# A change to a kernel

A Trainium2 kernel in raw Bass. Each change is traced through the code before it is run; then its result is given, and at the end why.

## The inputs

From the reference program:

~~~python
D_MODEL = 1024
BATCH = 1
SEQ = 256
DEPTH = 2
GRID_W = 64
CTX_LEN = 256
N_MIXERS = 2
N_A = (DEPTH + 1) // 2
N_B = DEPTH // 2
MLA_HEADS = 8
QK_NOPE = 128
QK_ROPE = 64
V_DIM = 128
QK_DIM = QK_NOPE + QK_ROPE
Q_LORA = 384
KV_LORA = 256
ROPE_THETA = 10000.0
Q_BLOCK = 128
GM_CHUNK = 128
GM_GROUPS = 8
GM_HALF = 2 * D_MODEL
GM_GROUP_DIM = GM_HALF // GM_GROUPS
FFN_HIDDEN = 4 * D_MODEL
N_MOD = 6
EPS = 1e-6
REL_BUCKETS = 32
REL_MAX_EXACT = 16
REL_MAX_DIST = 128
ATTN_HEADS = 8
GLA_HEADS = 4
GLA_DK = 64
GLA_DV = 128
GLA_RANK = 16
GLA_TAU = 16.0
GLA_CHUNK = 64
SWA_HEADS = ATTN_HEADS
SWA_KV_HEADS = 2
SWA_DH = 64
SWA_WINDOW = 128
MOBA_HEADS = ATTN_HEADS
MOBA_KV_HEADS = 2
MOBA_DH = 128
MOBA_BLOCK = 256
MOBA_TOPK = 3
MOBA_Q_CHUNK = 32
A_WIDTH = GLA_HEADS * GLA_DV
B_WIDTH = SWA_HEADS * SWA_DH
C_WIDTH = MOBA_HEADS * MOBA_DH
EVEN_WIDTH = A_WIDTH + B_WIDTH
EVEN_COLS = 2832
ODD_SPLITS = (C_WIDTH, MOBA_KV_HEADS * MOBA_DH, MOBA_KV_HEADS * MOBA_DH, C_WIDTH)
def setup_inputs(seed=0):
    out = dict(first_inputs(seed))
    for name, value in second_inputs(seed + 1).items():
        if name != "x":
            out[name + "_2"] = value
    return out
def setup_inputs(seed=0):
    import zlib
    import numpy as np
    out = dict(_drawn_inputs(seed))
    spreads = {}
    factors = {'ctx': 2.887,
     'norm_mix_g': 2.79,
     'mla_q_a_norm': 8.0,
     'mla_kv_a_norm': 8.0,
     'mla_q_norm': 8.0,
     'mla_k_norm': 8.0,
     'gm_ln_g': 4.91,
     'gm_ln_b': 8.0,
     'gm_bs': 4.926,
     'norm_gain_2': 3.822,
     'final_gain_2': 2.902,
     'rel_bias_2': 3.108,
     'gla_b_up_2': 3.451,
     'gla_norm_gain_2': 8.0,
     'swa_sinks_2': 8.0}
    for name, (base, spread) in spreads.items():
        noise = np.random.default_rng([zlib.crc32(name.encode()), seed]).standard_normal(out[name].shape)
        drawn = base * np.exp(spread * noise) if base else spread * noise
        out[name] = __import__('jax').numpy.asarray(drawn.astype(out[name].dtype))
    for name, factor in factors.items():
        out[name] = (out[name] * factor).astype(out[name].dtype)
    return out
~~~

## The kernel

This version passes the check below. Parts that the changes do not touch are left out, as marked.

~~~python
import numpy as np
from contextlib import ExitStack
import concourse.bass as bass
from concourse import mybir
P = 128
D = 1024
KT = D // P
S = 256
CTX = 256
SC = S + CTX
H = 8
Q_LORA, KV_LORA, ROPE = 384, 256, 64
# ... lines 13 to 15 left out
RING = 4
# ... lines 17 to 22 left out
ADA_MODS = 10
STAGES = [
    ("q_a", [1] * 3), ("kv_a", [1] * 3), ("q_b", [2] * 6), ("kv_b_k", [4] * 2), ("kv_b_v", [4] * 2),
    ("mla_out", [1] * 8),
# ... lines 27 to 34 stand in the diff
    def __init__(self):
        self.chunk0, self.group0 = {}, {}
        self.after_chunk, self.after_group = [], []
        steps = 0
        for name, ends in STAGES:
            self.chunk0[name] = len(self.after_chunk)
            self.group0[name] = len(self.after_group)
# ... lines 42 to 46 left out
SPLITS = [
    ("mla_in", 16), ("cq", 3), ("ckv", 4), ("mla_o", 8),
    ("ffn0_hid", 32), ("gm_in", 8), ("gm_s", 16), ("ffn1_hid", 32), ("even_o", 8), ("odd_o", 8),
]
def written(i):
# ... lines 52 to 58 stand in the diff
    banks = []
    for name, ends in STAGES:
        for g in range(sum(ends)):
            n = count.group0[name] + g
            if name in FOUR_BANKS:
                banks.append((n - count.group0[FOUR_BANKS[name]] + 2) % 4)
# ... lines 65 to 91 left out
def build_program(nc, vecs, consts, gm_rows, rel_ext, x_in, ctx_in, ada, weights,
# ... lines 93 to 96 left out
    count, split0 = Count(), split_base()
    chunk0, group0 = count.chunk0, count.group0
# ... lines 99 to 104 left out
    with hold:
        def sb(name, shape, dt=fp32, stack=hold):
            return stack.enter_context(nc.sbuf_tensor(name, shape, dt))
        def sem(name):
            return hold.enter_context(nc.semaphore(name))
# ... lines 110 to 124 left out
        scaled = sb("scaled", [P, 2, S + 2])
        rstd_tok = sb("rstd_tok", [P, 4])
        tile_f32 = sb("tile_f32", [P, 4, S])
        sq = sb("sq", [P, KT, S])
# ... lines 129 to 158 left out
        late = hold.enter_context(ExitStack())
# ... lines 160 to 168 left out
        with ExitStack() as gm:
# ... lines 170 to 173 left out
            ws = sb("ws", [P, 8, P], fp32, gm)
            mix_bias = sb("mix_bias", [P, GM // P // 2, P], fp32, gm)
            ln_stats = sb("ln_stats", [P, 2, 4, 6], fp32, gm)
# ... lines 177 to 184 stand in the diff
            z, zl = z_state[:, 0:2, :], z_state[:, 2:4, :]
            state = z_state[:, 0:3, :].rearrange("p n (t d) -> p n t d", t=2)
            cum = sb("cum", [P, 2, S], fp32, even)
# ... lines 188 to 193 stand in the diff
            decay = sb("decay", [P, 2, 2, 4], fp32, even)
            kl_tok = sb("kl_tok", [P, 2, 2, P], fp32, even)
            av = sb("av", [P, 2, 512], fp32, even)
            att = sb("att", [P, H, P], fp32, even)
            bq = sb("bq", [P, 4, S], fp32, even)
            bk = sb("bk", [P, S], fp32, even)
            bv = sb("bv", [P, S], fp32, even)
            bv_tok = sb("bv_tok", [P, 2, P], fp32, even)
            gate = sb("gate", [P, H, S], fp32, even)
# ... lines 203 to 208 stand in the diff
            oe_lo = sb("oe_lo", [P, KT, S], fp32r, even)
        with ExitStack() as odd:
            cq_o = sb("cq_o", [P, H, S], fp32, odd)
# ... lines 212 to 220 left out
        bank = [hold.enter_context(nc.psum_tensor(f"bank{i}", [P, 512], fp32)) for i in range(8)]
# ... lines 222 to 232 left out
        ident = const[:, 0:P]
# ... lines 234 to 236 left out
        def one_column(j):
            return const[:, P + 7 - j:P + 15 - j]
        small_in, x_in_sem, ctx_in_sem, rope_in = sem("small_in"), sem("x_loaded"), sem("ctx_loaded"), sem("rope_in")
        table_in, gm_in, masks_in = sem("table_in"), sem("gm_in"), sem("masks_in")
        raw_in = [sem(f"raw_in{i}") for i in range(RING)]
        ada_in = [sem(f"ada_in{i}") for i in range(RING)]
        weight_hi, weight_lo, matmul_steps = sem("weight_hi"), sem("weight_lo"), sem("matmul_steps")
        evacuated = sem("evacuated")
        split_src, split_hi, split_lo = sem("split_src"), sem("split_hi"), sem("split_lo")
        hid_squared = sem("hid_squared")
        silu_ready, first_used, rows_ready, first_cols = (
            sem(n) for n in ("silu_ready", "first_used", "first_rows_ready", "first_cols"))
        ada_used, ada_added, silu_spread, silu_row_ready = (
            sem(n) for n in ("ada_used", "ada_added", "silu_spread", "silu_row_ready"))
        setup = sem("setup")
        squared, square_sums, sums_ready, std_ready = (
            sem(n) for n in ("squared", "square_sums", "sums_ready", "std_ready"))
# ... lines 254 to 259 stand in the diff
        q_squared, q_sums, q_sums_read, q_sum_added, q_std, q_ready = (
            sem(n) for n in ("q_squared", "q_sums", "q_sums_read", "q_sum_added", "q_std", "q_ready"))
        pe_gained, rotated, k_squared, k_sums, k_std, k_rstd, k_spread, k_ready = (
            sem(n) for n in ("rope_gained", "rotated", "k_squared", "k_sums", "k_std", "k_rstd",
                             "k_spread", "k_ready"))
        class Attention:
            def __init__(self, name):
                (self.scores, self.logits, self.negmax, self.probs, self.normed, self.turned,
                 self.turned_read, self.values) = (
                    sem(f"{name}_{n}") for n in ("scores", "logits", "negmax", "probs", "normed",
                                                 "turned", "turned_read", "values"))
        latent, window, blocks = Attention("latent"), Attention("window"), Attention("blocks")
        table_sums, table_out, table_stored, table_skewed, bias_turned, bias_ready = (
            sem(n) for n in ("table_sums", "table_out", "table_stored", "table_skewed",
                             "bias_turned", "bias_ready"))
        ln_counted, ln_var, ln_std, v_normed, ws_sums, ws_sum_ready, mixed = (
            sem(n) for n in ("ln_counted", "ln_var", "ln_std", "v_normed", "ws_sums", "ws_sum_ready", "mixed"))
        g_z, g_z_ready, g_ln, g_cum, g_last, g_exp, g_factors, g_turned, g_tok = (
            sem("gla_" + n) for n in ("z", "z_ready", "ln", "cum", "last", "exp", "factors",
                                      "k_turned", "k_tok"))
        g_kv, g_state, g_att, g_att_ready, g_o, g_squared, g_sums, g_std, g_rstd, g_spread = (
            sem("gla_" + n) for n in ("kv", "state", "att", "att_ready", "o", "o_squared",
                                      "o_sums", "o_std", "o_rstd", "o_spread"))
        v_turned, v_tok, att_zero = sem("v_turned"), sem("v_tok"), sem("att_zero")
        out_ready, out_written = sem("out_ready"), sem("out_written")
# ... lines 285 to 289 left out
        def _(sp):
            def load_weights(c, it=None):
                slot = c % RING
                if it is not None or c >= RING:
                    sp.wait_ge(weight_lo, at(c - RING + 1, it, 8))
                row = c if it is None else ds(c + it * 8, 1)
                src = weights[row] if it is None else weights[row].rearrange("o p n -> (o p) n")
                sp.dma_start(raw[:, slot, :], src).then_inc(raw_in[slot], 16)
            def load_ada(a, it=None):
                slot = a % RING
# ... lines 300 to 305 left out
                sp.dma_start(ada_raw[:, slot, :], src).then_inc(ada_in[slot], 16)
# ... lines 307 to 326 left out
            sp.wait_ge(latent.values, H)
# ... lines 328 to 357 left out
        def _(pe):
# ... lines 359 to 364 left out
            def weight(c, col, width):
                slot = c % RING
                return w_hi[:, slot, col:col + width], w_lo[:, slot, col:col + width]
            def project(name, k_tiles, a, width=S, tiles=KT, locals_=None, it=None, per=0, a_wait=None,
                        a_sem=split_lo, banks=2):
                c0, n0 = chunk0[name], group0[name]
                for i in (range(len(dict(STAGES)[name])) if locals_ is None else locals_):
                    pe.wait_ge(weight_lo, at(c0 + i + 1, it, 8))
                    for t in range(tiles):
# ... lines 374 to 379 left out
                        dst = bank[n % 2] if banks == 2 else bank[(g + 2) % 4]
# ... lines 381 to 385 left out
            def late(name, a, groups, ks=range(KT), a_wait=None, a_sem=split_lo):
                for g in groups:
                    n, c = group0[name] + g, chunk0[name] + g
                    if ks[0] == 0:
                        pe.wait_ge(weight_lo, c + 1)
                        if bank_free[n]:
                            pe.wait_ge(evacuated, bank_free[n])
                    for k in ks:
                        if a_wait is not None:
                            pe.wait_ge(a_sem, a_wait(k))
                        last = split_product(bank[bank_of[n]][:, 0:S], weight(c, k * P, P), a(k), k == 0, k == KT - 1)
                    if ks[-1] == KT - 1:
                        last.then_inc(matmul_steps, 1)
# ... lines 399 to 483 left out
            def query_sums(i):
                pe.wait_ge(q_squared, i + 1)
                n, col, sel = (1, i, ones[:, 0:1]) if i < H else (2, H + 2 * (i - H), const[:, P + 16:P + 18])
                for qt in range(2):
                    at_ = qt * 2 * H + col
# ... lines 489 to 613 left out
            with pe.Fori(0, 2) as it:
                for b in range(2):
                    n = group0["gm_v"] + 2 * b
                    project_tokens("gm_v", range(4 * b, 4 * b + 4), (3 - 2 * b - 1, 3 - 2 * b), normed, 2, 512,
                                   it=it, groups=(at(n - 2, it, 4), at(n - 2, it, 4)),
                                   a_wait=(lambda k: split0["gm_in"] + k + 1) if b == 0 else None)
# ... lines 620 to 627 left out
            for t in range(GM // P):
                if t >= 2:
                    pe.wait_ge(split_src, written(split0["gm_s"] + t - 2))
# ... lines 631 to 634 left out
            with pe.Fori(0, 2) as it:
                run(project("gm_out", 16, lambda k: (s_hi[:, k, :], s_lo[:, k, :]), locals_=range(8),
                            it=it, per=4, a_wait=lambda k: split0["gm_s"] + k + 1))
# ... lines 638 to 645 left out
            def turn(att_, u, src):
                pe.wait_ge(att_.normed, u + 1)
                if u >= 2:
                    pe.wait_ge(att_.turned_read, u - 1)
# ... lines 650 to 653 left out
            def values(att_, heads, h, turned, part, slot, bank_free):
                pe.wait_ge(att_.turned_read, 2 * h + 2)
                pe.wait_ge(split_src, written(bank_free - 1))
# ... lines 657 to 661 left out
                last.then_inc(att_.values, 1)
# ... lines 663 to 671 left out
            def beat_turn(att_, b, probs):
                if b >= 1:
                    pe.wait_ge(att_.turned_read, 2 * b)
                for u in (2 * b, 2 * b + 1):
                    pe.wait_ge(att_.normed, u + 1)
                    for kt in range(u % 2 + 1):
                        last = pe.transpose(bank[6][:, (u % 2 + kt) * P:(u % 2 + kt + 1) * P],
                                            probs[:, u % 2, kt * P:(kt + 1) * P], ident)
                    last.then_inc(att_.turned, 1)
            def beat_values(att_, heads, h, turned, part, paired, i0):
# ... lines 682 to 688 stand in the diff
                        last = pe.matmul(bank[2][part(h), qt * P:(qt + 1) * P], v(kt),
                                         turned[:, (2 * h + qt) % 4, kt, :], start=kt == 0, stop=kt == qt)
                last.then_inc(att_.values, 1)
            def beat(att_, heads, b, probs, turned, part, paired, i0):
# ... lines 693 to 703 left out
            def raw_start(name, stage_in, number, part):
                wait = {"a_wait": lambda k: RAW[stage_in] + k + 1, "a_sem": raw_lo}
                late(name, act, [0], **wait)
                sum_squares(number, by_token=True)
                turn_biases(part)
            def window_beat(b):
                beat(window, window_heads, b, prob, prob_t, pair, True, split0["even_o"])
            raw_start("even_s", "even_in", 4, 2)
            late("even_s", act, range(1, 4))
            pe.wait_ge(evacuated, group0["even_s"] + 2)
            for tt in range(2):
# ... lines 715 to 721 stand in the diff
                    pe.wait_ge(bias_ready, 6)
                    pe.wait_ge(v_tok, 1)
                    pe.wait_ge(evacuated, group0["even_a"])
                if g == 1:
# ... lines 726 to 740 stand in the diff
                    pe.wait_ge(g_factors, 1)
                    for tt in range(2):
                        for p_ in range(2):
                            last = pe.transpose(bank[3][:, (2 * tt + p_) * P:(2 * tt + p_ + 1) * P],
                                                kl[:, p_, tt * P:(tt + 1) * P], ident)
                    last.then_inc(g_turned, 1)
                    pe.wait_ge(window.logits, 2 * H)
                    for tt in range(2):
                        for h in range(4):
                            at_ = (2 * tt + h // 2) * P
# ... lines 751 to 753 left out
                if g == 1:
                    pe.wait_ge(g_tok, 1)
                    for n in range(3):
                        rows = slice((n % 2) * 64, (n % 2 + 1) * 64)
                        for h in range(4):
                            at_ = (n // 2) * S + (h // 2) * P
                            last = pe.matmul(bank[3 if n == 1 else 7][pair(h), at_:at_ + P],
# ... lines 761 to 767 stand in the diff
                        for tt in range(2):
                            tok = slice((h // 2) * S + tt * P, (h // 2) * S + (tt + 1) * P)
                            last = pe.matmul(bank[4 + h % 2][:, tok], av[:, tt, h * P:(h + 1) * P],
                                             att[:, (h % 2) * 4 + 2 * tt + h // 2, :], start=True, stop=False)
                            for n in (2 * tt, 2 * tt + 1):
                                if n > 0:
                                    at_ = (h // 2) * S + n * 64
                                    last = pe.matmul(bank[4 + h % 2][:, at_:at_ + 64],
                                                     state[pair(h), n - 1, h // 2, :],
# ... lines 777 to 801 stand in the diff
            def block_heads(h):
                return cq_o[:, h, :], ck_o[:, h // 4, :], lambda kt: cv_o[:, kt, (h // 4) * P:(h // 4 + 1) * P]
            def block_beat(b):
                beat(blocks, block_heads, b, prob_o, prob_t_o, lambda h: slice(0, P), False, split0["odd_o"])
            def block_values(h):
                beat_values(blocks, block_heads, h, prob_t_o, lambda h: slice(0, P), False, split0["odd_o"])
# ... lines 808 to 818 left out
            for g in range(8):
                late("odd_q", act, [g])
                if g > 0:
                    pe.wait_ge(evacuated, group0["odd_q"] + g)
                    block_beat(g - 1)
            pe.wait_ge(evacuated, group0["odd_q"] + 8)
            beat_scores(blocks, block_heads, 7)
            late("odd_out", odd_o, range(2), range(4), a_wait=odd_o_wait)
# ... lines 827 to 829 left out
            late("odd_out", odd_o, range(2), range(4, 5), a_wait=odd_o_wait)
# ... lines 831 to 833 left out
            late("odd_out", odd_o, range(4), range(5, 6), a_wait=odd_o_wait)
            block_values(7)
            late("odd_out", odd_o, range(4), range(6, 7), a_wait=odd_o_wait)
            late("odd_out", odd_o, range(4), range(7, 8), a_wait=odd_o_wait)
# ... lines 838 to 840 left out
        def _(act):
            def convert(c, it=None, per=0):
                if c >= n_chunks:
                    return
                slot = c % RING
                act.wait_ge(raw_in[slot], at(16 * (1 + c // RING), it, 32))
                if c >= RING:
                    act.wait_ge(matmul_steps, at(after_chunk[c - RING], it, per))
                act.activation(w_hi[:, slot, :], raw[:, slot, :], ACT.Copy).then_inc(weight_hi, 1)
            def split(i, hi):
                act.wait_ge(split_src, written(i))
                act.activation(hi, tile_f32[:, i % 4, :], ACT.Copy).then_inc(split_hi, 1)
            def evacuate(name, g, dst, func=ACT.Copy, scale=1.0, width=S, it=None, groups=0, steps=0,
                         bank_=None, square=None):
                n = group0[name] + g
                src = bank[n % 2 if bank_ is None else bank_][:, 0:width]
                act.wait_ge(matmul_steps, at(after_group[n], it, steps))
                if square is not None:
                    act.activation(square, src, ACT.Square)
                act.activation(dst, src, func, scale=scale).then_inc(evacuated, 1)
            def root(dst, src, n, wait, value, done):
                act.wait_ge(wait, value)
                act.activation(dst, src, ACT.Sqrt, scale=1.0 / n, bias=eps[0:dst.shape[0], :]).then_inc(done, 1)
            def raw_tile(name, k, g, it=None, groups=0):
                act.wait_ge(evacuated, at(group0[name] + k + 1, it, groups))
                o = slice(k, k + 1) if it is None else ds(it * groups + k, 1)
                act.activation(act_hi[:, o, 0:S], x[:, o, :], ACT.Copy, scale=g(o)).then_inc(raw_hi, 1)
            def square_residual(name, k, it=None, groups=0):
                act.wait_ge(evacuated, at(group0[name] + k + 1, it, groups))
                o = slice(k, k + 1) if it is None else ds(it * groups + k, 1)
                act.activation(sq[:, o, :], x[:, o, :], ACT.Square).then_inc(squared, 1)
# ... lines 872 to 1004 left out
            def ffn(stage, norm_number, shift, g_, after_norm):
# ... lines 1006 to 1008 left out
                with act.Fori(0, 4) as it:
                    for g in range(8):
# ... lines 1011 to 1015 left out
                        act.wait_ge(evacuated, at(n + 1, it, 8))
                        act.activation(relu[:, g % 2, :], scaled[:, g % 2, 0:S], ACT.Relu,
                                       bias=scaled[:, g % 2, S:S + 1]).then_inc(relu_ready, 1)
                        act.wait_ge(relu_ready, at(r + 3, it, 8))
                        act.activation(hid_hi[:, ds(it * 8 + g, 1), :], relu[:, g % 2, :],
                                       ACT.Square).then_inc(split_hi, 1)
# ... lines 1022 to 1039 left out
            for g in range(8):
                act.wait_ge(evacuated, group0["gm_u0"] + g + 1)
                act.activation(u_gm[:, g, :], scaled[:, g % 2, 0:S], ACT.Gelu,
                               bias=scaled[:, g % 2, S:S + 1]).then_inc(gated, 1)
# ... lines 1044 to 1076 left out
            bias_part(2)
            for g in range(6):
                convert(chunk0["even_s"] + g + 4)
                if g == 4:
# ... lines 1081 to 1094 stand in the diff
                if g == 2:
                    act.wait_ge(g_z_ready, 2)
                    act.activation(zl, z, ACT.Abs).then_inc(act_own, 1)
                    act.wait_ge(act_own, 1)
# ... lines 1099 to 1106 left out
            for j in range(4):
                convert(chunk0["even_av"] + j + 4)
                window_beat(5 + j)
                if j == 0:
                    for t in range(2):
                        for n in range(4):
                            tok = slice(n * 64, (n + 1) * 64)
                            ins = act.activation(e_last[:, t, tok], cum[:, t, tok], ACT.Exp, scale=-1.0 / TAU,
                                                 bias=decay[:, 0, t, n:n + 1])
                    ins.then_inc(g_exp, 1)
            act.wait_ge(tok_scale, 1)
            act.wait_ge(evacuated, group0["even_av"])
# ... lines 1119 to 1139 stand in the diff
            norm(5, by_token=True)
            bias_part(3)
            for g in range(8):
                act.wait_ge(evacuated, group0["odd_g"] + g + 1)
                act.activation(gate_o[:, g, :], gate_o[:, g, :], ACT.Silu).then_inc(gated, 1)
                convert(chunk0["odd_g"] + g + 4)
            for g in range(2):
                convert(chunk0["odd_k"] + g + 4)
            convert(chunk0["odd_v"] + 4)
            act.wait_ge(tok_scale, 2)
            act.wait_ge(evacuated, group0["odd_v"])
# ... lines 1151 to 1168 left out
        def _(dve):
# ... lines 1170 to 1174 left out
            def convert(c, it=None):
                if c >= n_chunks:
                    return
                slot = c % RING
                dve.wait_ge(weight_hi, at(c + 1, it, 8))
                dve.tensor_tensor(w_lo[:, slot, :], raw[:, slot, :], w_hi[:, slot, :].bitcast(fp32),
                                  ALU.subtract).then_inc(weight_lo, 1)
# ... lines 1182 to 1189 left out
            def modulate_loop(a, it=None):
                q = a % 4
                dve.wait_ge(ada_in[q], at(16 * ((ADA_FIRST + a) // RING + 1), it, 16))
                dve.tensor_tensor_reduce(ada_raw[:, q, :], ada_raw[:, q, :], silu_row[:], 1.0, 0.0,
                                         ALU.mult, ALU.add, ada_col[:, q:q + 1]).then_inc(ada_used, 1)
                if q == 3:
                    dve.wait_ge(ada_used, at(a + 1, it, 4))
                    lo = vec_at["ada_b0"][0] + 2 * KT + a - 3
                    dst, bias_ = ((mods_flat[:, a - 3:a + 1], vec[:, lo:lo + 4]) if it is None
                                  else (mods_flat[:, ds(it * 4 + a - 3, 4)], vec[:, ds(it * 4 + lo, 4)]))
                    dve.tensor_tensor(dst, ada_col[:], bias_, ALU.add).then_inc(ada_added, 1)
# ... lines 1201 to 1203 left out
            def gain_of(i, scale, g):
                dve.scalar_tensor_tensor(gain[:, i, :], scale, 1.0, g, ALU.add, ALU.mult).then_inc(gains, 1)
                dve.wait_ge(gains, i + 1)
            def normed_tile(i, src, g, rs, shift=None):
                if i >= 4:
                    dve.wait_ge(split_lo, i - 3)
                dst = tile_f32[:, i % 4, :]
# ... lines 1211 to 1214 left out
                ins.then_inc(split_src, 1)
# ... lines 1216 to 1223 left out
            def evacuate(name, g, dst, rows=P, width=S, it=None, groups=0):
                n = group0[name] + g
                dve.wait_ge(matmul_steps, at(after_group[n], it, groups))
                dve.tensor_tensor(dst, bank[bank_of[n] if name[0] in "eo" else (g + 2) % 4][0:rows, 0:width],
                                  rstd[0:rows, 0:width], ALU.mult).then_inc(evacuated, 1)
# ... lines 1229 to 1241 left out
            def residual(name, g, gate=None, it=None, groups=0, steps=0):
# ... lines 1243 to 1245 left out
                if it is None:
                    dst, src = x[:, g, :], bank[bank_of[n]][:, 0:S]
                else:
                    dst, src = x[:, ds(it * groups + g, 1), :], bank[n % 2][:, 0:S].unsqueeze(1)
# ... lines 1250 to 1419 left out
            with dve.Fori(0, 2) as it:
                for j in range(8):
# ... lines 1422 to 1424 left out
                    if j % 4 == 3:
                        b = j // 4
                        for tt in range(2):
                            dve.wait_ge(evacuated, at(group0["gm_v"] + 2 * b + tt + 1, it, 4))
# ... lines 1429 to 1435 left out
            for tt in range(2):
                dve.wait_ge(ln_std, tt + 1)
                then(dve.reciprocal(ln_mv[:, tt, 3:4], ln_mv[:, tt, 2:3]))
                dve.tensor_scalar(v_gm[:, tt, :], v_gm[:, tt, :], ln_mv[:, tt, 0:1], ln_mv[:, tt, 3:4],
                                  ALU.subtract, ALU.mult).then_inc(v_normed, 1)
# ... lines 1441 to 1450 left out
            dve.wait_ge(evacuated, group0["gm_out"])
            for t in range(GM // P):
                i = split0["gm_s"] + t
                dst = tile_f32[:, i % 4, :].rearrange("p (n q) -> p n q", n=2)
# ... lines 1455 to 1459 left out
                dve.tensor_tensor(tile_f32[:, i % 4, :], tile_f32[:, i % 4, :], u_gm[:, t, :],
                                  ALU.mult).then_inc(split_src, 1)
# ... lines 1462 to 1471 left out
            def beat_logits(a, logits_, sinks, scale, bias_of, b):
                for qt in range(2):
# ... lines 1474 to 1477 left out
                    dve.scalar_tensor_tensor(logits_[:, qt, 0:w], bank[4 + b % 2][:, qt * P:qt * P + w], scale,
                                             bias[:, bias_of(b), S - w:S], ALU.mult, ALU.add).then_inc(a.logits, 1)
                    dve.wait_ge(a.logits, u + 1)
                    then(dve.reduce_max(small[:, 48 + u:49 + u], logits_[:, qt, 0:w], AX.X))
                    if sinks:
                        dve.tensor_scalar(small[:, u:u + 1], small[:, 48 + u:49 + u], V("sinks", bias_of(b), 1), -1.0,
                                          ALU.max, ALU.mult).then_inc(a.negmax, 1)
                    else:
                        dve.tensor_scalar(small[:, u:u + 1], small[:, 48 + u:49 + u], -1.0, None,
                                          ALU.mult).then_inc(a.negmax, 1)
# ... lines 1488 to 1490 left out
            def beat_tile(a, slot, heads_done, i0, gates):
                dve.wait_ge(a.values, heads_done)
                if slot >= 4 or i0 + slot >= 4:
                    dve.wait_ge(split_lo, i0 + slot - 3)
                dve.tensor_tensor(tile_f32[:, (i0 + slot) % 4, :], bank[2][:, 0:S],
                                  gates[:, slot, :], ALU.mult).then_inc(split_src, 1)
# ... lines 1497 to 1505 stand in the diff
            def window_rest(b):
# ... lines 1507 to 1515 stand in the diff
                window_rest(g)
                if g == 1:
                    dve.wait_ge(g_z, 2)
# ... lines 1519 to 1521 left out
                if g == 3:
# ... lines 1523 to 1526 left out
                    dve.tensor_scalar(decay[:, 0], cum[:].rearrange("p a (n c) -> p a n c", n=4)[:, :, :, 63],
                                      1.0 / TAU, None, ALU.mult).then_inc(g_last, 1)
            for j in range(4):
                window_logits(5 + j)
                convert(chunk0["even_av"] + j + 4)
                window_rest(5 + j)
                if j == 1:
                    dve.wait_ge(g_exp, 1)
                    dve.scalar_tensor_tensor(qe[:], aq[:], 0.125, e_pos[:], ALU.mult, ALU.mult)
                    dve.tensor_tensor(ke[:], ak[:], e_neg[:], ALU.mult)
# ... lines 1537 to 1547 stand in the diff
                    for p_ in range(2):
                        dve.copy_predicated(att[:, 4 * p_:4 * p_ + 4, :],
                                            causal.unsqueeze(1).to_broadcast([P, 4, P]),
                                            bank[4 + p_][:].rearrange("p (h c) -> p h c", h=4)).then_inc(g_att_ready, 1)
                if g == 1:
                    dve.wait_ge(g_kv, 3)
                    for n in range(3):
# ... lines 1555 to 1557 left out
                        else:
                            dve.wait_ge(g_state, n)
                            dve.scalar_tensor_tensor(state[:, n, 0, :], state[:, n - 1, 0, :],
                                                     decay[:, 1, 0, n:n + 1], kv[:, 0, :], ALU.mult, ALU.add)
# ... lines 1562 to 1570 stand in the diff
                dve.wait_ge(g_spread, 4 * (h // 2) + 4)
                then(dve.scalar_tensor_tensor(o_gla[:, h % 2, :], gate[:, h, :], V("gla_gain"),
                                              bank[6 if h < 2 else 2][:, (h % 2) * S:(h % 2 + 1) * S],
                                              ALU.mult, ALU.mult))
                dve.tensor_tensor(tile_f32[:, i % 4, :], bank[4 + h % 2][:, (h // 2) * S:(h // 2 + 1) * S],
                                  o_gla[:, h % 2, :], ALU.mult).then_inc(split_src, 1)
            output_projection("even_out", RAW["odd_in"], vec_column("norm_gain_2", KT))
# ... lines 1578 to 1588 left out
                    beat_logits(blocks, logit_o, False, P ** -0.5, lambda h: H + h, b)
            def block_rest(b):
                if b < H:
                    beat_probs(blocks, prob_o, False, b)
                if b >= 2:
                    beat_tile(blocks, b - 2, b - 1, split0["odd_o"], gate_o)
            dve.wait_ge(gated, 8 + 8)
            for g in range(8):
                if g == 0:
                    dve.wait_ge(evacuated, group0["odd_q"])
                evacuate("odd_q", g, cq_o[:, g, :])
                if g > 0:
                    block_logits(g - 1)
# ... lines 1602 to 1611 left out
            for k in range(KT):
                dve.scalar_tensor_tensor(result[:, k, :], x[:, k, :], V("final_gain", k, 1), rstd[:, 0:S],
                                         ALU.mult, ALU.mult).then_inc(out_ready, 1)
        @block.gpsimd
        def _(pool):
            def split(i, hi, lo):
                pool.wait_ge(split_hi, i + 1)
                pool.tensor_tensor(lo, tile_f32[:, i % 4, :], hi.bitcast(fp32), ALU.subtract).then_inc(split_lo, 1)
# ... lines 1620 to 1639 left out
            for i in range(12):
                pool.wait_ge(evacuated, group0["q_b"] + i + 1)
# ... lines 1642 to 1644 left out
                pool.tensor_tensor(sq[:, i % 8, :], q, q, ALU.mult).then_inc(q_squared, 1)
# ... lines 1646 to 1650 left out
            for h in range(H):
                pool.wait_ge(evacuated, group0["kv_b_k"] + h + 1)
                if h >= 4:
                    pool.wait_ge(k_sums, h - 3)
                pool.tensor_tensor(sq_k(h), kn[:, h, :], kn[:, h, :], ALU.mult).then_inc(k_squared, 1)
            split_output("mla_o", om_hi, om_lo)
            sum_squares(1)
            def ffn(stage, norm):
                with pool.Fori(0, 4) as it:
                    for g in range(8):
                        i = split0[stage + "_hid"] + g
                        pool.wait_ge(relu_ready, at(32 * (stage == "ffn1") + g + 3, it, 8))
                        pool.tensor_tensor(tile_f32[:, i % 4, :], relu[:, g % 2, :], relu[:, g % 2, :],
                                           ALU.mult).then_inc(hid_squared, 1)
# ... lines 1665 to 1671 left out
            for k in range(KT):
                split(split0["gm_in"] + k, s_hi[:, k, :], s_lo[:, k, :])
            pool.dma_start(ws[:], gm_ws).then_inc(gm_in, 16)
            pool.dma_start(sq[:, 4:8, :].rearrange("p a b -> p (a b)"), gm_rows.partition_broadcast(P)).then_inc(gm_in, 16)
            for t in range(GM // P):
                split(split0["gm_s"] + t, s_hi[:, t, :], s_lo[:, t, :])
# ... lines 1678 to 1686 stand in the diff
            sum_squares(6)
def constants():
    const = np.zeros((P, P + 18), np.float32)
# ... lines 1690 to 1695 left out
    row, col = (tok // 64).astype(np.float32), (tok % 64).astype(np.float32)
# ... lines 1697 to 1726 left out
def chunks_of(w):
    t = tiles(w)
    n, p, k, _ = t.shape
    flat = t.transpose(0, 2, 1, 3).reshape(n * k, P, P)
    per = 6 if k == 3 else 8
    flat = flat.reshape(n * k // per, per, P, P).transpose(0, 2, 1, 3).reshape(-1, P, per * P)
    return np.concatenate([flat, np.zeros((flat.shape[0], P, CW - per * P), w.dtype)], -1)
def chunks_by_token(w, width):
    k, per, n = w.shape[0] // P, CW // width, w.shape[1] // width
    return w.reshape(k // per, per, P, n, width).transpose(3, 0, 2, 1, 4).reshape(-1, P, CW)
def kernel(**inputs):
# ... lines 1738 to 1764 left out
    aq, ak, av, down, a_gate, bq, bk, bv, b_gate = np.split(
        w_e, np.cumsum([256, 256, 512, 16, 512, 512, 128, 128]), 1)
    def paired(w):
        return w.reshape(-1, 2, 4, 64).transpose(0, 2, 1, 3).reshape(-1, 512)
    w_out_e = a["w_out_even_2"][0]
    w_out_e = np.concatenate([paired(w_out_e[512:].T).T, w_out_e[:512]], 0)
    down = np.concatenate([down, np.zeros((D, P - 16), down.dtype)], 1)
    cq, ck, cv, c_gate = np.split(w_o, np.cumsum([1024, 256, 256]), 1)
    gm_in = a["gm_w_in"][0]
    weights = np.concatenate([
        chunks_of(a["mla_wq_a"][0]), chunks_of(wkv_a), chunks_of(wq_b),
        chunks_of(np.ascontiguousarray(wkv_b[:, :, 0]).reshape(KV_LORA, -1)),
        chunks_by_token(np.ascontiguousarray(wkv_b[:, :, 1]).reshape(KV_LORA, -1), 512),
        chunks_of(a["mla_wo"][0]),
# ... lines 1779 to 1786 stand in the diff
    assert weights.shape == (Count().chunks, P, CW), weights.shape
    ada = a["ada_w"].reshape(2, KT, P, 6, CW)
    ada_chunks = [ada[0, k, :, m] for m in range(2) for k in range(KT)]
# ... lines 1790 to 1813 left out
~~~

## The check

Each version is built for the chip and then run in the instruction-level simulator with its race detector on. The run must end, and the outputs must be finite and agree with the reference within bounds. A version can fail by a data race, a semaphore race, a deadlock, NaN or inf, wrong values, a read of memory that it has not written, or a refusal by the build. The simulator fills memory that was never written with NaN and refuses most reads of bytes that still belong to an earlier tile.

## Change 1, to the kernel above

~~~diff
--- before.py
+++ after.py
@@ -27,8 +27,8 @@
     ("ffn0_up", [1] * 32), ("ffn0_down", [0, 0, 0, 1] * 8),
     ("gm_u0", [1] * 8), ("gm_v", [0, 0, 0, 2] * 4), ("gm_u1", [1] * 8), ("gm_out", [0, 1] * 8),
     ("ffn1_up", [1] * 32), ("ffn1_down", [0, 0, 0, 1] * 8),
-    ("even_s", [1] * 6), ("even_bg", [1] * 4), ("even_a", [1] * 5), ("even_av", [0, 0, 0, 2]),
-    ("even_ag", [1] * 4), ("even_out", [1] * 8),
+    ("even_s", [1] * 6), ("even_a", [1] * 5), ("even_av", [0, 0, 0, 2]),
+    ("even_g", [1] * 8), ("even_out", [1] * 8),
     ("odd_g", [1] * 8), ("odd_k", [1] * 2), ("odd_v", [0, 2]), ("odd_q", [1] * 8), ("odd_out", [1] * 8),
 ]
 class Count:
@@ -52,7 +52,7 @@
     base = split_base()
     return i + 1 - sum(32 for name in ("ffn0_hid", "ffn1_hid") if i > base[name])
 RAW = {name: 8 * i for i, name in enumerate(["ffn0_in", "gm_in", "ffn1_in", "even_in", "odd_in"])}
-FOUR_BANKS = {'even_s': 'even_s', 'even_bg': 'even_s', 'odd_g': 'odd_g', 'odd_k': 'odd_g'}
+FOUR_BANKS = {'even_s': 'even_s', 'odd_g': 'odd_g', 'odd_k': 'odd_g'}
 TOKEN_BANKS = {'even_av': (3, 7), 'odd_v': (3, 7)}
 OUT_BANKS = ('even_out', 'odd_out')
 def banks_of_groups(count):
@@ -177,8 +177,6 @@
             ln_mv = sb("ln_mv", [P, 2, 4], fp32, gm)
         with ExitStack() as even:
             masks = sb("masks", [P, 2 * S + P], fp32, even)
-            down = sb("down", [16, S], fp32, even)
-            w_up = sb("w_up", [16, S], fp32, even)
             aq = sb("aq", [P, 2, S], fp32, even)
             ak = sb("ak", [P, 2, S], fp32, even)
             z_state = sb("z_state", [P, 4, S], fp32, even)
@@ -188,6 +186,7 @@
             e_pos = sb("e_pos", [P, 2, S], fp32, even)
             e_neg = sb("e_neg", [P, 2, S], fp32, even)
             e_last = sb("e_last", [P, 2, S], fp32, even)
+            down, w_up = e_last[0:16, 0, :], e_last[0:16, 1, :]
             qe = sb("qe", [P, 2, S], fp32, even)
             ke = sb("ke", [P, 2, S], fp32, even)
             kl = sb("kl", [P, 2, S], fp32, even)
@@ -203,6 +202,8 @@
             rms_gla = sb("rms_gla", [H, P], fp32, even)
             o_gla = e_last
             logit = sb("logit", [P, 2, S], fp32, even)
+            late_held = sb("late_held", [P, 2, S], fp32, even)
+            held = [scaled[:, 0, 0:S], scaled[:, 1, 0:S], late_held[:, 0, :], late_held[:, 1, :]]
             prob = sb("prob", [P, 2, S], fp32, even)
             prob_t = sb("prob_t", [P, 4, 2, P], fp32, even)
             oe_hi = sb("oe_hi", [P, KT, S], fp32r, even)
@@ -254,6 +255,7 @@
         dve_own, act_own = sem("dve_own"), sem("act_own")
         raw_hi, raw_lo, shift_hi, shift_lo, gains = (
             sem(n) for n in ("raw_hi", "raw_lo", "shift_hi", "shift_lo", "gains"))
+        tiles_held = sem("tiles_held")
         relu_ready, gated, std_tok, tok_scale = (
             sem(n) for n in ("relu_ready", "gated", "std_tok", "tok_scale"))
         lora_sums, lora_std, lora_rstd = sem("lora_sums"), sem("lora_std"), sem("lora_rstd")
@@ -682,7 +684,10 @@
                 slot = h // 2 if paired else h
                 pe.wait_ge(att_.turned_read, 2 * h + 2)
                 if slot >= 1:
-                    pe.wait_ge(split_src, written(i0 + slot - 1))
+                    if paired:
+                        pe.wait_ge(tiles_held, slot)
+                    else:
+                        pe.wait_ge(split_src, written(i0 + slot - 1))
                 v = heads(h)[2]
                 for qt in range(2):
                     for kt in range(qt + 1):
@@ -715,7 +720,6 @@
                 pe.transpose(bank[7][:, tt * P:(tt + 1) * P], bv[:, tt * P:(tt + 1) * P],
                              ident).then_inc(v_turned, 1)
             late("even_s", act, range(4, 6))
-            late("even_bg", act, range(4))
             for g in range(5):
                 late("even_a", act, [g])
                 if g == 0:
@@ -726,15 +730,15 @@
                     pe.wait_ge(masks_in, 32)
                     pe.wait_ge(evacuated, group0["even_a"] + 1)
                     for t in range(2):
-                        pe.matmul(bank[7][:, t * S:(t + 1) * S], w_up[:, t * P:(t + 1) * P], down[:],
+                        pe.matmul(bank[7][:, t * S:(t + 1) * S], w_up[:, t * P:(t + 1) * P], down,
                                   start=True, stop=True).then_inc(g_z, 1)
                 window_beat(g)
             pe.wait_ge(g_z_ready, 2)
             for j in range(4):
                 project_tokens("even_av", [j], TOKEN_BANKS["even_av"], act, 2, 512, chunks_all=4)
                 window_beat(5 + j)
-            for g in range(4):
-                late("even_ag", act, [g])
+            for g in range(8):
+                late("even_g", act, [g])
                 if g == 0:
                     window_beat(9)
                     pe.wait_ge(evacuated, group0["even_av"] + 2)
@@ -761,7 +765,7 @@
                                              kl_tok[rows, n // 2, h // 2, (h % 2) * 64:(h % 2 + 1) * 64],
                                              av[rows, n // 2, h * P:(h + 1) * P], start=True, stop=True)
                         last.then_inc(g_kv, 1)
-                if g == 2:
+                if g == 3:
                     pe.wait_ge(g_att_ready, 2)
                     pe.wait_ge(g_state, 3)
                     for h in range(4):
@@ -777,25 +781,27 @@
                                                      qe[pair(h), h // 2, n * 64:(n + 1) * 64], start=False,
                                                      stop=n == 2 * tt + 1)
                         last.then_inc(g_o, 1)
+                if g == 5:
+                    pe.wait_ge(window.turned_read, 2 * H)
+                    for row in range(H):
+                        h, tt = divmod(row, 2)
+                        pe.wait_ge(g_squared, h + 1)
+                        last = pe.matmul(bank[6][0:H, 0:P], one_column(row), sq[:, h, tt * P:(tt + 1) * P],
+                                         start=row == 0, stop=row == H - 1)
+                    last.then_inc(g_sums, 1)
+                if g == 7:
+                    pe.wait_ge(g_rstd, 1)
+                    pe.wait_ge(tiles_held, 4)
+                    for row in range(H):
+                        h, tt = divmod(row, 2)
+                        at_ = (h % 2) * S + tt * P
+                        pe.matmul(bank[6 if h < 2 else 2][:, at_:at_ + P], ident[0:H, row:row + 1].to_broadcast([H, P]),
+                                  rms_gla[0:H, :], start=True, stop=True).then_inc(g_spread, 1)
             def even_o(k):
                 return oe_hi[:, k, :], oe_lo[:, k, :]
             def even_o_wait(k):
                 return split0["even_o"] + k + 1
-            pe.wait_ge(window.turned_read, 2 * H)
-            for row in range(H):
-                h, tt = divmod(row, 2)
-                pe.wait_ge(g_squared, h + 1)
-                last = pe.matmul(bank[6][0:H, 0:P], one_column(row), sq[:, h, tt * P:(tt + 1) * P],
-                                 start=row == 0, stop=row == H - 1)
-            last.then_inc(g_sums, 1)
             late("even_out", even_o, range(2), range(4), a_wait=even_o_wait)
-            pe.wait_ge(g_rstd, 1)
-            pe.wait_ge(split_src, written(split0["even_o"] + 3))
-            for row in range(H):
-                h, tt = divmod(row, 2)
-                at_ = (h % 2) * S + tt * P
-                pe.matmul(bank[6 if h < 2 else 2][:, at_:at_ + P], ident[0:H, row:row + 1].to_broadcast([H, P]),
-                          rms_gla[0:H, :], start=True, stop=True).then_inc(g_spread, 1)
             late("even_out", even_o, range(2, 4), range(4))
             late("even_out", even_o, range(4), range(4, 8), a_wait=even_o_wait)
             late("even_out", even_o, range(4, 8))
@@ -1081,14 +1087,8 @@
                     act.wait_ge(v_turned, 2)
                     act.activation(bv_tok[:], bank[7][:, 0:S].rearrange("p (a b) -> p a b", a=2),
                                    ACT.Copy).then_inc(v_tok, 1)
-            for g in range(4):
-                act.wait_ge(evacuated, group0["even_bg"] + g + 1)
-                act.activation(gate[:, 4 + g, :], gate[:, 4 + g, :], ACT.Silu).then_inc(gated, 1)
-                convert(chunk0["even_bg"] + g + 4)
             def window_beat(b):
                 beat(window, logit, prob, prob_t, True, b)
-                if b % 2 == 1 and b >= 3:
-                    split(split0["even_o"] + b // 2 - 1, oe_hi[:, b // 2 - 1, :])
             for g in range(5):
                 convert(chunk0["even_a"] + g + 4)
                 window_beat(g)
@@ -1119,21 +1119,29 @@
             for tt in range(2):
                 evacuate("even_av", tt, av[:, tt, :], scale=rstd_tok[:, 2 + tt:3 + tt], width=512,
                          bank_=TOKEN_BANKS["even_av"][tt])
-            for g in range(4):
-                convert(chunk0["even_ag"] + g + 4)
+            def gate_silu(g):
+                act.wait_ge(evacuated, group0["even_g"] + g + 1)
+                act.activation(gate[:, (g + 4) % 8, :], gate[:, (g + 4) % 8, :], ACT.Silu).then_inc(gated, 1)
+            for g in range(8):
+                convert(chunk0["even_g"] + g + 4)
                 if g == 0:
                     window_beat(9)
                     act.wait_ge(g_turned, 1)
                     act.activation(kl_tok[:], bank[3][:].rearrange("p (a b c) -> p a b c", a=2, b=2),
                                    ACT.Copy).then_inc(g_tok, 1)
-            for h in range(4):
-                act.wait_ge(g_o, 4)
-                act.activation(sq[:, h, :], bank[4 + h % 2][:, (h // 2) * S:(h // 2 + 1) * S],
-                               ACT.Square).then_inc(g_squared, 1)
-            for g in range(4):
-                act.wait_ge(evacuated, group0["even_ag"] + g + 1)
-                act.activation(gate[:, g, :], gate[:, g, :], ACT.Silu).then_inc(gated, 1)
-            root(rms_gla[:], bank[6][0:H, 0:P], P, g_sums, 1, g_std)
+                if g == 4:
+                    for i in range(4):
+                        gate_silu(i)
+                    for h in range(4):
+                        act.wait_ge(g_o, 4)
+                        act.activation(sq[:, h, :], bank[4 + h % 2][:, (h // 2) * S:(h // 2 + 1) * S],
+                                       ACT.Square).then_inc(g_squared, 1)
+                if g == 6:
+                    root(rms_gla[:], bank[6][0:H, 0:P], P, g_sums, 1, g_std)
+                    for h in range(4):
+                        split(split0["even_o"] + h, oe_hi[:, h, :])
+            for g in range(4, 8):
+                gate_silu(g)
             for h in range(4):
                 split(split0["even_o"] + 4 + h, oe_hi[:, 4 + h, :])
             output_projection("even_out", vec_column("norm_gain_2", KT))
@@ -1497,9 +1505,6 @@
             for j, dst in enumerate([bk[:], bv[:], bq[:, 0, :], bq[:, 1, :], bq[:, 2, :], bq[:, 3, :]]):
                 evacuate("even_s", j, dst)
                 convert(chunk0["even_s"] + j + 4)
-            for g in range(4):
-                evacuate("even_bg", g, gate[:, 4 + g, :])
-                convert(chunk0["even_bg"] + g + 4)
             def window_logits(b):
                 if b < H:
                     beat_logits(window, logit, True, 0.125, lambda h: (h % 2) * 4 + h // 2, b)
@@ -1507,9 +1512,9 @@
                 if b < H:
                     beat_probs(window, prob, True, b)
                 if b % 2 == 1 and b >= 3:
-                    beat_tile(window, b // 2 - 1, b - 1, split0["even_o"], gate[:, 4:8, :])
-            dve.wait_ge(gated, 4)
-            for g, dst in enumerate([down[:], aq[:, 0, :], aq[:, 1, :], ak[:, 0, :], ak[:, 1, :]]):
+                    dve.wait_ge(window.values, b - 1)
+                    dve.tensor_copy(held[b // 2 - 1], bank[2][:, 0:S]).then_inc(tiles_held, 1)
+            for g, dst in enumerate([down, aq[:, 0, :], aq[:, 1, :], ak[:, 0, :], ak[:, 1, :]]):
                 evacuate("even_a", g, dst, rows=16 if g == 0 else P)
                 window_logits(g)
                 convert(chunk0["even_a"] + g + 4)
@@ -1537,11 +1542,11 @@
                     dve.tensor_tensor(kl[:], ak[:], e_last[:], ALU.mult).then_inc(g_factors, 1)
             dve.wait_ge(att_zero, 1)
             causal = masks[:, 2 * S:2 * S + P].bitcast(mybir.dt.uint32)
-            for g in range(4):
+            for g in range(8):
                 if g == 0:
-                    dve.wait_ge(evacuated, group0["even_ag"])
-                evacuate("even_ag", g, gate[:, g, :])
-                convert(chunk0["even_ag"] + g + 4)
+                    dve.wait_ge(evacuated, group0["even_g"])
+                evacuate("even_g", g, gate[:, (g + 4) % 8, :])
+                convert(chunk0["even_g"] + g + 4)
                 if g == 0:
                     window_rest(9)
                     dve.wait_ge(g_att, 8)
@@ -1562,9 +1567,11 @@
                             dve.scalar_tensor_tensor(state[:, n, 1, :], state[:, n - 1, 1, :],
                                                      decay[:, 1, 1, n:n + 1], kv[:, 1, :], ALU.mult,
                                                      ALU.add).then_inc(g_state, 1)
-            dve.wait_ge(g_std, 1)
-            dve.reciprocal(rms_gla[:], rms_gla[:]).then_inc(g_rstd, 1)
+                if g == 6:
+                    dve.wait_ge(g_std, 1)
+                    dve.reciprocal(rms_gla[:], rms_gla[:]).then_inc(g_rstd, 1)
             dve.wait_ge(gated, 8)
+            dve.wait_ge(split_src, written(split0["even_o"] + 3))
             for h in range(4):
                 i = split0["even_o"] + 4 + h
                 dve.wait_ge(split_lo, i - 3)
@@ -1678,9 +1685,14 @@
             sum_squares(3)
             ffn("ffn1", 4)
             pool.wait_ge(sums_ready, 6)
-            pool.dma_start(w_up[:], gla_w_up).then_inc(masks_in, 16)
+            pool.dma_start(w_up, gla_w_up).then_inc(masks_in, 16)
             pool.dma_start(masks[:], consts["masks"]).then_inc(masks_in, 16)
             pool.memset(att[:], 0.0).then_inc(att_zero, 1)
+            pool.wait_ge(tiles_held, 4)
+            for k in range(4):
+                i = split0["even_o"] + k
+                pool.wait_ge(gated, k + 1)
+                pool.tensor_tensor(tile_f32[:, i % 4, :], held[k], gate[:, 4 + k, :], ALU.mult).then_inc(split_src, 1)
             split_output("even_o", oe_hi, oe_lo)
             sum_squares(5)
             split_output("odd_o", oo_hi, oo_lo)
@@ -1779,8 +1791,8 @@
         chunks_of(a["ffn_w1"][0]), chunks_of(a["ffn_w2"][0]),
         chunks_of(gm_in[:, :GM // 2]), chunks_by_token(gm_in[:, GM:], 512), chunks_of(gm_in[:, GM // 2:GM]), chunks_of(a["gm_w_out"][0]),
         chunks_of(a["ffn_w1"][1]), chunks_of(a["ffn_w2"][1]),
-        chunks_of(np.concatenate([bk, bv, paired(bq), paired(b_gate), down, aq, ak], 1)),
-        chunks_by_token(av, 512), chunks_of(a_gate), chunks_of(w_out_e),
+        chunks_of(np.concatenate([bk, bv, paired(bq), down, aq, ak], 1)),
+        chunks_by_token(av, 512), chunks_of(np.concatenate([paired(b_gate), a_gate], 1)), chunks_of(w_out_e),
         chunks_of(np.concatenate([c_gate, ck], 1)), chunks_by_token(cv, 256), chunks_of(cq),
         chunks_of(a["w_out_odd_2"][0]),
     ])
~~~

### Trace

1. The hunks, in order.
 - STAGES: `even_bg` and `even_ag` merge into `even_g`, 8 groups after `even_av`. `FOUR_BANKS` loses `even_bg`.
 - SBUF: `down` and `w_up` become rows 0 to 15 of `e_last`. `late_held` is new, and `held` has four views, two of them in `scaled`. There is a new semaphore `tiles_held`.
 - PE: `beat_values` waits on `tiles_held` when paired. The `even_bg` call goes. `even_g` gains the GLA output at g=3, sums at g=5 and spread at g=7.
 - ACT: the `even_bg` Silu and the window splits leave. `gate_silu`, squares, root and splits move into the `even_g` loop, and Silu 4 to 7 follow it.
 - DVE: the `even_bg` evacuation and `wait_ge(gated, 4)` go. `beat_tile` becomes a copy into `held`. The reciprocal moves to g=6, and a `split_src` wait is added.
 - Pool: four multiplies of `held[k]` by `gate[:, 4 + k, :]` into `tile_f32`, behind `tiles_held` 4 and `gated` k+1.
 - Host: weight columns are reordered.

2. Weights and indices. The stages hold 6+5+4+8 chunks against 6+4+5+4+4 before, 23 both times. The host order is bk, bv, bq, down, aq, ak, then av, then paired b_gate, a_gate. Group g goes to `gate[:, (g + 4) % 8, :]`, so groups 0 to 3 fill gates 4 to 7 (b) and groups 4 to 7 fill gates 0 to 3 (a). This agrees with `gate[:, 4 + k, :]` in Pool and `gate[:, h, :]` in DVE.

3. Space. Two [16, 256] fp32 tensors of 1 KiB per partition leave, and `late_held` takes 2 KiB. Growth is zero.

4. Is `e_last` overwritten while `down` or `w_up` is needed? PE reads both for `g_z`. DVE waits `g_z` 2 before its z work. ACT waits `g_z_ready` 2. The `ACT.Exp` into `e_last` stands at even_av j=0, after those waits in ACT's order, so the matmuls are finished. The DMA of `w_up` is covered by `pe.wait_ge(masks_in, 32)`, the total of both DMAs. Both views start at partition 0, and PE operands in SBUF are legal. Closed.

5. Bank 2. `held[b // 2 - 1]` is copied at b=3, 5, 7, 9 after `window.values` reaches 2, 4, 6, 8. PE, for h=2 and 3, waits `tiles_held` 1; for h=6 and 7 it waits 3. The spread into bank 2 waits `tiles_held` 4. Every overwrite follows the copy. `scaled` has its printed readers in the ffn and gm_u0 code, all earlier than `even`. Closed on printed lines.

6. Does the new interleave close a cycle? PE g=3 needs `g_att_ready` 2 and `g_state` 3, from DVE g=0 and g=1. ACT g=4 needs `evacuated` through group 3 and `g_o` 4, given at PE g=3. PE g=5 needs `g_squared` 4 from ACT g=4. ACT g=6 first converts, needing PE group 6, which is issued after the sums. It then takes `g_sums` 1. DVE g=6 evacuates, converts and takes `g_std` 1. PE g=7 issues its group and then waits `g_rstd` 1. ACT's splits at g=6 need Pool's four tiles, which need `tiles_held` 4 from DVE g=0 and `gated` 1 to 4 from ACT g=4. No cycle.

7. `tile_f32` and `split_src`. Pool writes slots whose former tiles its own ffn loop wrote and read; ACT made `hid_hi` from `relu` and did not read them. Pool's wait for `sums_ready` 6, which PE gives after waiting for Pool's `square_sums` behind that loop, orders the reuse on Pool. DVE waits `split_src` at even_o+3 before adding its own increments, so the two incrementers do not mix. Closed.

8. What is the value of `gated` when Pool reaches `pool.wait_ge(gated, k + 1)`? The even stage's increments are the eight in `gate_silu`. The semaphore has an earlier user: the gm_u0 loop ends `act.activation(u_gm[:, g, :], ...).then_inc(gated, 1)` for g in 0 to 7. That gives 8 before `even` begins. No printed line clears it, and the neighbouring counts are cumulative (`32 * (stage == "ffn1")`, `group0[...]`, `norm` numbers). Whether an omitted line clears it is not shown.

9. With a start of at least 8, Pool's waits for 1, 2, 3 and 4 are all already met. Only `tiles_held` 4 holds Pool back. That comes from `window_rest(9)` in DVE's even_g g=0, where only group 0 (gate 4) has been evacuated. ACT applies Silu to gates 4 to 7 at its g=4, four chunks later. Pool k=0 reads gate 4 while the in-place Silu that should precede it is still ahead. Pool k=1 to 3 reads gates 5 to 7, with neither DVE's evacuation nor the Silu ordered before the read.

10. Does another wait order Pool behind ACT? Pool's chain is `tiles_held` 4 from DVE. DVE g=0 depends on ACT through `window.values` 8, hence on ACT's probabilities, all of which precede `gate_silu(0)`. No ordering exists.

11. Why could the old version pass with the same count? Its `dve.wait_ge(gated, 4)` was equally short, but the `even_bg` Silu stood in ACT ahead of every window beat. `beat_tile` waited `window.values`, which followed ACT's probabilities; the Trainium skill's PSUM page calls the ScalarE queue strict FIFO. Likewise `wait_ge(gated, 8)` was backed by `g_std`, whose root came after Silu 0 to 3. For `odd`, `gated` 16 is backed by Silu preceding the block beats. The miscount was harmless there.

12. The second use. `dve.wait_ge(gated, 8)` is also already met. The root now sits at ACT g=6 and the Silu on gates 0 to 3 comes after the loop. DVE's other waits are `split_src` (Pool's tiles), `split_lo` (after ACT's splits at g=6) and `g_spread`. None follows `gate_silu(4..7)`. DVE reads `gate[:, h, :]` unordered with ACT's in-place write, a second race.

13. Remaining. `g_spread` overwrites bank 6 after `g_rstd`, so the root has read it. `e_last` as `o_gla` is written by DVE after its `kl` product. Both hold.

14. Weighing. Steps 9 and 12 give two unordered read and write pairs on `gate`; the Pool one is met first. Since the waits impose no order, the race stands whatever the timing. Stale bytes in gates 5 to 7 or wrong values are its possible other faces. The forecast is a data race on `gate`. The doubt is an unseen clear of `gated` between gm and even, without which everything else traced closes.

Verdict before the run: it fails with a data race (chance of passing: 24 in 100).

### Result

The version read memory that it had not written, or went out of bounds.

~~~text
RuntimeError: Attempt to read data for sbuf tensor gate (id: 87) accessed memory that's potentially conflicting with
  - hid_lo (line 107, 
~~~

## Trying a fix

Steps 8, 9 and 12 found this fault. The message, cut after `hid_lo (line 107,`, names `gate (id: 87)`: the read of bytes nothing had written as `gate`. A repair needs a count free of gm increments; a separate semaphore gives it, for `odd` too.

~~~diff
--- before.py
+++ after.py
@@ -256,5 +256,5 @@
         raw_hi, raw_lo, shift_hi, shift_lo, gains = (
             sem(n) for n in ("raw_hi", "raw_lo", "shift_hi", "shift_lo", "gains"))
-        tiles_held = sem("tiles_held")
+        tiles_held, gates_ready = sem("tiles_held"), sem("gates_ready")
         relu_ready, gated, std_tok, tok_scale = (
             sem(n) for n in ("relu_ready", "gated", "std_tok", "tok_scale"))
@@ -1122,5 +1122,5 @@
             def gate_silu(g):
                 act.wait_ge(evacuated, group0["even_g"] + g + 1)
-                act.activation(gate[:, (g + 4) % 8, :], gate[:, (g + 4) % 8, :], ACT.Silu).then_inc(gated, 1)
+                act.activation(gate[:, (g + 4) % 8, :], gate[:, (g + 4) % 8, :], ACT.Silu).then_inc(gates_ready, 1)
             for g in range(8):
                 convert(chunk0["even_g"] + g + 4)
@@ -1150,5 +1150,5 @@
             for g in range(8):
                 act.wait_ge(evacuated, group0["odd_g"] + g + 1)
-                act.activation(gate_o[:, g, :], gate_o[:, g, :], ACT.Silu).then_inc(gated, 1)
+                act.activation(gate_o[:, g, :], gate_o[:, g, :], ACT.Silu).then_inc(gates_ready, 1)
                 convert(chunk0["odd_g"] + g + 4)
             for g in range(2):
@@ -1571,5 +1571,5 @@
                     dve.wait_ge(g_std, 1)
                     dve.reciprocal(rms_gla[:], rms_gla[:]).then_inc(g_rstd, 1)
-            dve.wait_ge(gated, 8)
+            dve.wait_ge(gates_ready, 8)
             dve.wait_ge(split_src, written(split0["even_o"] + 3))
             for h in range(4):
@@ -1600,5 +1600,5 @@
                 if b >= 2:
                     beat_tile(blocks, b - 2, b - 1, split0["odd_o"], gate_o)
-            dve.wait_ge(gated, 8 + 8)
+            dve.wait_ge(gates_ready, 8 + 8)
             for g in range(8):
                 if g == 0:
@@ -1692,5 +1692,5 @@
             for k in range(4):
                 i = split0["even_o"] + k
-                pool.wait_ge(gated, k + 1)
+                pool.wait_ge(gates_ready, k + 1)
                 pool.tensor_tensor(tile_f32[:, i % 4, :], held[k], gate[:, 4 + k, :], ALU.mult).then_inc(split_src, 1)
             split_output("even_o", oe_hi, oe_lo)
~~~

`gates_ready` starts at zero and counts eight even and eight odd Silus, so the Pool waits 1 to 4 and the DVE waits 8 and 16 now stand behind the Silus they name. The new waits close no cycle in the printed order: ACT reaches Silu 0 to 3 before its splits need Pool. The remaining risks are a left-out wait on `gated` for these stages, the semaphore total, and a second fault hidden by the first read. Chance of passing: 80 in 100.

The patched version passed the check.

The run confirms that a separate count for the gate Silus removes the refused read; the patched version was not run on a chip. It cures the fault and gives up no part of the change. "A repair needs a count free of gm increments" is too strong: adding 8 to the even thresholds also supplies the order. Of the steps that the try names, 8 and 9 led to the refused read; step 12 found a second missing order from the same miscount. The DVE hunks for `even` and `odd` were not tested alone, and the `odd` read was already ordered.

## Why change 1 failed

The check's rule decides the case: most reads of bytes that still belong to an earlier tile are refused, and Pool's read of `gate` is one of them. Before the change, DVE evacuated gates 4 to 7 and multiplied by them itself, and ACT's order put their Silus ahead of the window beats. For gates 5 to 7 Pool inherited neither order. A chip would be harmed too: stale bytes could be multiplied into `tile_f32` (not run).

The trace in hindsight. Steps 8 and 9 found the cause; step 14 went wrong in the ranking. Step 9 already had gates 5 to 7 read with neither the evacuation nor the Silu ordered before the read. Step 14 still forecast a data race and left stale bytes as another possible face, without asking whether any write under the name `gate` existed by then. After g = 0, DVE still has `dve.wait_ge(g_att, 8)` before g = 1, while Pool is free, so the unwritten read at k = 1 is the likely one. The k = 0 read against the in-place Silu is a real missing order, but no run shows it reported.

Step 12's second fault follows from the code: ACT now issues Silus 4 to 7 after the root. The patched version orders it with `gates_ready` 8, but no run showed that fault by itself. Step 11 is right that the old order covered the short counts.

To carry over. When a change hands a tile to another engine behind a cumulative semaphore, add every increment from earlier stages to the threshold, or give the stage its own semaphore. If the wait proves already met, check whether the tile has been written at all under its name before calling the fault a race.
